# A change to a kernel

A Trainium2 kernel in raw Bass for eight cores. Each change is traced through the code before it is run; then its result is given, and at the end why.

## The inputs

From the reference program:

~~~python
D_MODEL = 1024
BATCH = 8
SEQ = 2048
DEPTH = 4
DEC_BATCH = 8
DEC_SEQ = 64
PAST_LEN = 1024
CHUNK = 64
D_MIX = D_MODEL
D_POOL = D_MIX // 2
D_CONV = D_MIX - D_POOL
POOL_WINDOWS = (2, 4, 8, 16)
N_POOL_GROUPS = len(POOL_WINDOWS)
POOL_GROUP = D_POOL // N_POOL_GROUPS
POOL_STATE = max(POOL_WINDOWS) - 1
N_CONV_HEADS = 8
CONV_HEAD = D_CONV // N_CONV_HEADS
CONV_WIDTH = 3
D_FF = ((8 * D_MODEL // 3 + 127) // 128) * 128
D_IN = D_POOL + 3 * D_CONV
EPS = 1e-6
kernel_name = "hybrid_pool_shortconv_streaming_encoder_step"
def setup_inputs(seed: int = 0) -> dict:
    key = jax.random.key(seed)
    ks = jax.random.split(key, 24)
    f32 = jnp.float32
    def nrm(k, shape, scale):
        return jax.random.normal(k, shape, f32) * scale
    def gain(k, shape):
        return 1.0 + 0.02 * jax.random.normal(k, shape, f32)
    return {
        "x_prompt": nrm(ks[0], (BATCH, SEQ, D_MODEL), 1.0),
        "x_sample": nrm(ks[1], (DEC_BATCH, DEC_SEQ, D_MODEL), 1.0),
        "state_pool": nrm(ks[2], (DEPTH, DEC_BATCH, POOL_STATE, D_POOL), 1.0),
        "state_conv": nrm(ks[3], (DEPTH, DEC_BATCH, CONV_WIDTH - 1, D_CONV), 1.0),
        "state_ffn_conv": nrm(ks[4], (DEPTH, DEC_BATCH, CONV_WIDTH - 1, 2 * D_FF), 1.0),
        "w_in": nrm(ks[5], (DEPTH, D_MODEL, D_IN), D_MODEL ** -0.5),
        "pool_mix": nrm(ks[6], (DEPTH, N_POOL_GROUPS, POOL_GROUP, POOL_GROUP), POOL_GROUP ** -0.5),
        "pool_scale": gain(ks[7], (DEPTH, D_POOL)),
        "conv_w": nrm(ks[8], (DEPTH, CONV_WIDTH, D_CONV), CONV_WIDTH ** -0.5),
        "g_pool_out": gain(ks[9], (DEPTH, D_POOL)),
        "g_conv_out": gain(ks[10], (DEPTH, D_CONV)),
        "w_out": nrm(ks[11], (DEPTH, D_MIX, D_MODEL), D_MIX ** -0.5),
        "g_pre_mix": gain(ks[12], (DEPTH, D_MODEL)),
        "g_post_mix": gain(ks[13], (DEPTH, D_MODEL)),
        "g_pre_ffn": gain(ks[14], (DEPTH, D_MODEL)),
        "g_post_ffn": gain(ks[15], (DEPTH, D_MODEL)),
        "w_up": nrm(ks[16], (DEPTH, D_MODEL, 2 * D_FF), D_MODEL ** -0.5),
        "ffn_conv_w": nrm(ks[17], (DEPTH, CONV_WIDTH, 2 * D_FF), CONV_WIDTH ** -0.5),
        "w_down": nrm(ks[18], (DEPTH, D_FF, D_MODEL), D_FF ** -0.5),
        "g_final": gain(ks[19], (D_MODEL,)),
    }
~~~

## The kernel

This version passes the check below. Parts that the changes do not touch are left out, as marked.

~~~python
import numpy as np
from contextlib import ExitStack
import concourse.bass as bass
import concourse.mybir as mybir
from concourse.bass_utils import run_bass_kernel_spmd
F32 = mybir.dt.float32
BF16 = mybir.dt.bfloat16
ALU = mybir.AluOpType
AF = mybir.ActivationFunctionType
NCORES = 8
L = 4
D = 1024
KT = 8
DFF = 2816
NPAIR = 22
# ... lines 16 to 19 left out
PBANK = 512
ZORDER = (3, 2, 1, 0)
V_PSCALE, V_GPOOL, V_GCONV, V_CW, V_FW = 0, 4, 8, 12, 24
NV_L = 156
NV = L * NV_L
G_PREM, G_POSTM, G_PREF, G_POSTF, G_FIN = 0, 1, 2, 3, 4 * L
# ... lines 26 to 31 left out
    def up(self, key):
        self.n += self.step
        self.at[key] = self.n
        return self.step
# ... lines 36 to 40 left out
    def wait_ge(self, sem, key):
        if self.counting:
            return
        v = sem.at[key]
        if self.seen.get(id(sem), 0) < v:
            self.seen[id(sem)] = v
            self.i.wait_ge(sem.h, v)
# ... lines 48 to 57 left out
    def ap(self, lo, hi, p=128):
        assert 0 <= lo < hi <= self.n, (lo, hi, self.n)
        return self.t[0:p, lo:hi]
# ... lines 61 to 104 left out
NT = 17
HB = 1040
HS = 2080
HW = 2144
NB = 1104
# ... lines 110 to 117 stand in the diff
        return HS, 64
    return (128 * t, 128) if t < 8 else (HB + 128 * (t - 8), 128)
def cat_col(a):
    return a if a < HB else a - HB + 1024
# ... lines 122 to 161 stand in the diff
    return USE_AT[u] % NXS
def writer_of_tile(l, kind, t):
    if kind == "u":
        return (l, "o", t)
    return (l - 1, "d", t) if l else ("i", 0, t)
def unit_no(l, kind, i):
    return l * NU + {"z": 0, "o": 8, "ua": 12, "da": 34, "ub": 45, "db": 67}[kind] + i
def slots_of_units():
    read = []
# ... lines 171 to 177 stand in the diff
    for q in range(NSLOT, L * NU):
        slot.append(slot[read[q - NSLOT]])
    return read, slot
# ... lines 181 to 184 left out
def build_nc():
    nc = bass.Bass("TRN2", target_bir_lowering=False)
    tab = unit_table()
    xp_d = nc.dram_tensor("xp", [SEQ, D], F32, kind="ExternalInput").ap()
    xs_d = nc.dram_tensor("xs", [DSEQ, D], F32, kind="ExternalInput").ap()
# ... lines 190 to 192 left out
    vec_d = nc.dram_tensor("vecs", [128, NV], F32, kind="ExternalInput").ap()
# ... lines 194 to 201 left out
    res_d = nc.dram_tensor("res", [NT, 128, D], F32, kind="Internal").ap()
# ... lines 203 to 205 left out
    with es:
        def sbuf(name, n32):
            return es.enter_context(nc.sbuf_tensor("sb_" + name, [128, n32], F32))
        def sem(name, step=1):
            return Sem(es.enter_context(nc.semaphore(name)), step)
# ... lines 211 to 228 left out
        ps = es.enter_context(nc.psum_tensor("psum_all", [128, 8 * PBANK], F32))
        Z_MM = sem("z_product")
# ... lines 231 to 234 left out
        T_MM = sem("tile_turned_in_psum")
# ... lines 236 to 238 left out
        A_SQ = sem("head_squares")
        A_LN = sem("head_log")
        A_RT = sem("head_roots")
# ... lines 242 to 248 stand in the diff
        D_INIT = sem("constants_set")
        D_VEC = sem("gains_folded")
        D_CU = sem("gated_u")
        D_PO = sem("pooled")
        D_TAP = sem("conv_tap")
        D_MB = sem("conv_gated")
        D_FIN = sem("head_normed")
# ... lines 256 to 261 stand in the diff
        P_ID = sem("identity_set")
        P_HV = sem("pool_history_set")
        P_HC = sem("conv_history_set")
        P_IN = sem("sample_history_set")
        P_LEV = sem("pool_level")
        P_SUM = sem("pool_sum")
        P_KV = sem("pool_rows_kept")
# ... lines 269 to 275 stand in the diff
        X_OUT = [sem("x_out_%d" % k, 16) for k in range(NXS)]
        H_IN = [sem("tile_turned_%d" % k, 16) for k in range(2)]
        G_IN = {k: sem("gain_in_" + k, 16) for k in ("post", "pre")}
        PM_IN = sem("pool_mix_in", 16)
        VEC_IN = sem("vectors_in", 16)
# ... lines 281 to 288 stand in the diff
        hv = [V(b_h, kt * HW // 2, HW, BF16) for kt in range(KT)]
        h3 = b_h[:, :].bitcast(BF16).rearrange("p (k c) -> p k c", k=KT)
        wslot = [V(b_w, s * UNIT // 2, UNIT, BF16) for s in range(NSLOT)]
        gain = {"post": V(b_g, 0, D), "pre": V(b_g, D, D)}
        vec = V(b_vec, 0, NV)
        pmix = V(b_pm, 0, 512, BF16)
        ones128 = V(b_cst, 0, 128, BF16)
        onesblk = V(b_cst, 64, 128, BF16)
# ... lines 297 to 300 left out
        tmp = [V(b_tp, i * D, D) for i in range(2)]
# ... lines 302 to 304 left out
        def take(n, cnt, dt=F32):
            nonlocal o
            w = n if dt == F32 else n // 2
            vs = [V(b_r, o + i * w, n, dt) for i in range(cnt)]
            o += w * cnt
            return vs
        cat_a = take(1024, KT, BF16)
# ... lines 312 to 318 stand in the diff
        sqc = take(368, 2, BF16)
        sqp = take(368, 2, BF16)
        rts = take(736, 2)
# ... lines 322 to 330 left out
        def cat(k, a, n):
            a = cat_col(a)
            return cat_a[k].ap(a, a + n) if a < 1024 else cat_b[k].ap(a - 1024, a - 1024 + n)
# ... lines 334 to 336 left out
        def bank(k, lo, hi, p=128):
            return ps[0:p, k * PBANK + lo:k * PBANK + hi]
        def pair(k, p=128):
            return ps[0:p, k * 2 * PBANK:(k + 1) * 2 * PBANK]
        def ss(u, c, p):
            k = NORM_AT[u] % 8 * 2 + c if c < 2 else 16 + POST_AT[u] % 8 * 2 + c - 2
            return b_ss[0:p, k:k + 1]
        def rows(u):
# ... lines 345 to 360 stand in the diff
                return None
            w = NORMS[i]
# ... lines 363 to 396 left out
        def run_pe(pe):
            held = {}
            def own(k, sem_, key):
                if k in held:
                    pe.wait_ge(*held[k])
                held[k] = (sem_, key)
            def h_ready(l, kind, lo, hi):
                for t in range(NT):
                    a, p = tile_col(t)
                    if a < hi and a + p > lo:
# ... lines 407 to 414 stand in the diff
                for kt in range(KT):
                    m = pe.i.matmul(bank(2 * k + kt // 4, kt % 4 * 128, kt % 4 * 128 + p),
                                    src.ap(kt * 128, kt * 128 + 128, p), ident.ap(0, p, p), start=True, stop=True)
                m.then_inc(T_MM.h, T_MM.up(u))
            def z_product(l, p, m):
                ci, j = PARTS[l][p]
# ... lines 421 to 433 left out
            def pool_mix(l, p):
                ci, j = PARTS[l][p]
                n = ZTILES[ci][1]
                k = 4 + p % 2
                own(k, D_FIN, (l, p, 1))
                pe.wait_ge(PM_IN, l)
                pe.wait_ge(D_PO, (l, p))
                pe.i.matmul(bank(k, 0, n), pmix.ap(j * 128, j * 128 + 128), pooled[p % 2].ap(0, n),
# ... lines 442 to 453 stand in the diff
                a, p = tile_col(t)
                pairs_of[u] = k
                own(2 * k, D_POST, u)
                own(2 * k + 1, D_POST, u)
# ... lines 458 to 464 stand in the diff
                    w = wslot[W_SLOT[q]]
                    for hf in range(2):
# ... lines 467 to 473 left out
            def down_product(u, k, give_back):
                l, _, t = u
                blk, src, base = ("a", act_a, 0) if t < 8 else ("b", act_b, HB)
# ... lines 477 to 511 left out
            def up_product_b(l, i, t_):
# ... lines 513 to 516 left out
                for c, k in enumerate(up_banks[i, t_]):
# ... lines 518 to 520 left out
                    for kt in range(KT):
                        c0 = kt * 256 + t_ * 128
                        m = pe.i.matmul(bank(k, 0, 370), w.ap(c0, c0 + 128), hv[kt].ap(a - 2, a + 368),
                                        start=kt == 0, stop=kt == KT - 1)
                m.then_inc(U_MM.h, U_MM.up((l, "b", i, t_)))
# ... lines 526 to 565 stand in the diff
                for t, k in zip(DB_TILES, DB_PAIRS):
                    down_product((l, "d", t), k, t == DB_TILES[-1])
        ua_pair = {}
        def run_act(act):
            def root(u, which):
                p = rows(u)
                c = 2 if which == "post" else 0
                act.wait_ge(D_INIT, 0)
                act.wait_ge(A_SSQ, (u, which))
                act.i.activation(out=ss(u, c + 1, p), in_=ss(u, c, p), func=AF.Ln,
                                 bias=epsv.ap(0, 1, p)).then_inc(A_TLN.h, A_TLN.up((u, which)))
                act.wait_ge(A_TLN, (u, which))
                act.i.activation(out=ss(u, c + 1, p), in_=ss(u, c + 1, p), func=AF.Exp,
                                 scale=-0.5).then_inc(A_TRT.h, A_TRT.up((u, which)))
            def squares_post(u):
# ... lines 581 to 609 stand in the diff
                act.wait_ge(P_HV, (l, p))
                if p >= 2:
                    act.wait_ge(D_PO, (l, p - 2))
                act.i.activation(out=vb[p % 2].ap(16, 16 + n), in_=bank(0, 0, n),
                                 func=AF.Copy).then_inc(A_Z.h, A_Z.up((l, p, 0)))
                act.wait_ge(Z_MM, (l, p, 1))
                if p >= 2:
# ... lines 617 to 630 stand in the diff
            def newest_tap(l, p):
# ... lines 632 to 650 stand in the diff
                f = up_slot(0, i, t_)
                act.wait_ge(U_MM, (l, "a", i, t_))
                if i >= 2:
                    act.wait_ge(P_GATE, (l, "a", i - 2))
                act.i.activation(out=b_r[:, f:f + 1024], in_=pair(ua_pair[l, i, t_]), func=AF.Copy,
                                 scale=vcol(l, V_FW + 88 + i + NPAIR * t_)).then_inc(A_UT.h, A_UT.up((l, "a", i, t_)))
            def up_taps_b(l, i, t_):
# ... lines 658 to 671 left out
                m.then_inc(A_UT.h, A_UT.up((l, "b", i, t_)))
            def silu(l, blk, i):
                n = NB if blk == "b" else 1024
                f = up_slot(blk == "b", i, 0)
# ... lines 676 to 717 stand in the diff
                    squares_pre((l, "d", t))
                squares_post((l, "d", DA_TILES[-1]))
# ... lines 720 to 730 left out
        def run_dve(dve):
            def pre_norm(u):
                p = rows(u)
                x = xv[slot_of(u)].ap(0, D, p)
                dve.wait_ge(*rooted(u, "pre"))
                g, key = gain_of(u)
                dve.wait_ge(G_IN[g], key)
                if is_final(u):
                    dve.i.scalar_tensor_tensor(x, x, ss(u, 1, p), gain[g].ap(0, D, p), ALU.mult,
                                               ALU.mult).then_inc(D_Y.h, D_Y.up(u))
                else:
                    dve.i.scalar_tensor_tensor(hst[NORM_AT[u] % 2].ap(0, D, p), x, ss(u, 1, p), gain[g].ap(0, D, p),
                                               ALU.mult, ALU.mult).then_inc(D_HST.h, D_HST.up(u))
            def post_norm(u):
                p = rows(u)
                dve.wait_ge(*rooted(u, "post"))
                dve.wait_ge(G_IN["post"], u[:2])
# ... lines 748 to 762 stand in the diff
                                           ALU.add).then_inc(D_TAP.h, D_TAP.up((l, p, 1)))
                dve.wait_ge(D_TAP, (l, p, 1))
                dve.i.scalar_tensor_tensor(c, cu.ap(0, n), vcol(l, V_CW + j), c, ALU.mult,
                                           ALU.add).then_inc(D_TAP.h, D_TAP.up((l, p, 0)))
            def pooling(l, p):
                ci, j = PARTS[l][p]
                n = ZTILES[ci][1]
                dve.wait_ge(P_SUM, (l, p))
                if p >= 2:
                    dve.wait_ge(PM_MM, (l, p - 2))
                dve.i.scalar_tensor_tensor(pooled[p % 2].ap(0, n), Tfin[p % 2].ap(0, n), 1.0 / (2 << j),
                                           vb[p % 2].ap(16, 16 + n), ALU.mult,
# ... lines 775 to 781 stand in the diff
            def head_norm(l, p, pool):
                ci, j = PARTS[l][p]
                a, n = ZTILES[ci]
                dve.wait_ge(A_RT, (l, p))
# ... lines 786 to 792 stand in the diff
                ci, j = PARTS[l][p]
                n = ZTILES[ci][1]
                cu = cub[p % 2]
# ... lines 796 to 838 left out
            for g in range(4):
                w = 2 << g
                dve.i.memset(invc[g].ap(0, 16), 1.0).then_inc(D_INIT.h, D_INIT.up(("inv", g)))
                dve.wait_ge(D_INIT, ("inv", g))
                for t in range(min(w - 1, 16)):
                    dve.i.memset(invc[g].ap(t, t + 1), float(w) / (t + 1))
# ... lines 845 to 890 stand in the diff
                        dve.i.tensor_copy(h3[:, :, HB - 2:HB],
                                          h3[:, :, 1022:1024]).then_inc(D_HALO.h, D_HALO.up(l))
# ... lines 893 to 906 left out
        def run_pool(pool):
            issued = [0]
            def weights(n):
                for _ in range(n):
                    q = issued[0]
                    if q == L * NU:
                        return
                    issued[0] += 1
                    if q >= NSLOT and not pool.counting:
                        pool.wait_ge(*release[READ[q - NSLOT]])
                    k = W_SLOT[q]
                    pool.i.dma_start(out=wslot[k].ap(0, UNIT),
                                     in_=wts_d[unit_source(q)]).then_inc(W_IN[k].h, W_IN[k].up(q))
# ... lines 920 to 923 left out
            def root(u, which):
                p = rows(u)
                c = 2 if which == "post" else 0
                pool.wait_ge(A_SSQ, (u, which))
                pool.i.tensor_tensor(ss(u, c + 1, p), ss(u, c, p), epsv.ap(0, 1, p),
                                     ALU.add).then_inc(P_EPS.h, P_EPS.up((u, which)))
# ... lines 930 to 943 stand in the diff
            def pool_history(l, p):
                ci, j = PARTS[l][p]
# ... lines 946 to 956 left out
            def conv_history(l, p):
                ci, j = PARTS[l][p]
# ... lines 959 to 967 left out
            def keep_pool_rows(l, p):
                ci, j = PARTS[l][p]
# ... lines 970 to 992 left out
            def sums(l, p):
                ci, j = PARTS[l][p]
# ... lines 995 to 1018 left out
            def gate(l, blk, i):
# ... lines 1020 to 1023 left out
                dst = (act_b if blk == "b" else act_a)[i].ap(0, n)
                pool.i.tensor_tensor(dst, b_r[:, g:g + n], b_r[:, v:v + n],
                                     ALU.mult).then_inc(P_GATE.h, P_GATE.up((l, blk, i)))
            pool.wait_ge(D_INIT, "id")
# ... lines 1028 to 1045 stand in the diff
                    sums(l, p)
# ... lines 1047 to 1083 stand in the diff
                    root((l, "d", t), "post")
                    root((l, "d", t), "pre")
                weights(11)
# ... lines 1087 to 1097 left out
        def run_sp(sp):
            def load_gain(slot, row, key):
                sp.i.dma_start(out=gain[slot].ap(0, D), in_=gain_d[row:row + 1, :].broadcast_to([128, D])).then_inc(
                    G_IN[slot].h, G_IN[slot].up(key))
            def load_x(k):
# ... lines 1103 to 1112 left out
                if k < 2 * NT:
                    src = rows_of(u[2], xp_d, xs_d)
                else:
                    src = res_d[u[2], 0:p, :]
                    w = (u[0], "o", u[2]) if u[1] == "d" else (u[0] - 1, "d", u[2])
                    sp.wait_ge(X_OUT[slot_of(w)], w)
                sp.i.dma_start(out=xv[x].ap(0, D, p), in_=src).then_inc(X_IN[x].h, X_IN[x].up(u))
            def store_x(u):
                p, x = rows(u), slot_of(u)
                if is_final(u):
# ... lines 1123 to 1129 stand in the diff
                if u[0] == "i" and USE_AT[u] >= 2:
                    load_x(USE_AT[u] + NXS - 2)
                if u[0] != "i":
                    store_x(u)
                if not is_final(u) and not by_pe(u):
                    sp.wait_ge(D_HST, u)
                    a, p = tile_col(u[2])
                    k = NORM_AT[u] % 2
                    sp.i.dma_start_transpose(out=h3[:, :, a:a + p], in_=hst[k].ap(0, D, p)).then_inc(
                        H_IN[k].h, H_IN[k].up(u))
                if u[0] != "i":
                    load_x(USE_AT[u] + NXS - 2)
            load_x(0)
# ... lines 1143 to 1164 stand in the diff
                    sp.wait_ge(D_POST, (l - 1, "d", DB_TILES[-1]))
                    load_gain("post", 4 * l + G_POSTM, (l, "o"))
                sp.wait_ge(D_HST, last)
# ... lines 1168 to 1252 left out
~~~

## The check

Each version is built for the chip and then run in the instruction-level simulator with its race detector on. The run must end, and the outputs must be finite and agree with the reference within bounds. A version can fail by a data race, a semaphore race, a deadlock, NaN or inf, wrong values, a read of memory that it has not written, or a refusal by the build. The simulator fills memory that was never written with NaN and refuses most reads of bytes that still belong to an earlier tile.

## Change 1, to the kernel above

~~~diff
--- before.py
+++ after.py
@@ -110,8 +110,8 @@
 GAP = 1024
 ZTILES = ((0, 352), (352, 336), (688, 336), (HB, 368), (HB + 368, 368), (HB + 736, 368))
 NPART = 24
-BURST = 12
-TURNED = 6
+FIRST = 6
+TURNED = 8
 NU = 78
 def tile_col(t):
     if t == 16:
@@ -122,40 +122,49 @@
 def parts_of(l):
     if l:
         return [(ci, j) for ci in range(6) for j in ZORDER]
-    first = [(0, 3), (1, 3), (0, 2), (1, 2), (2, 3), (2, 2), (0, 1), (1, 1), (2, 1), (3, 3), (3, 2), (3, 1),
-             (0, 0), (1, 0), (2, 0), (3, 0)]
-    return first + [(ci, j) for ci in (4, 5) for j in ZORDER]
+    return [(ci, j) for j in ZORDER for ci in (0, 1)] + [(ci, j) for ci in range(2, 6) for j in ZORDER]
 PARTS = [parts_of(l) for l in range(L)]
 PART_AT = [{cj: p for p, cj in enumerate(PARTS[l])} for l in range(L)]
-INIT_IN = {0: (3, 4, 5), 2: (6,), 3: (7,), 5: (8,), 6: (9,), 7: (10,), 9: (11,), 10: (12,), 11: (13,), 13: (14,),
-           14: (15,), 15: (16,)}
-def z_late(l, p):
+MIX_STEPS = [(12, 13, 14, 15, 16, 17, 18, 19, 20, 21, 22, 23)] + [(7, 8, 11, 12, 13, 15, 16, 17, 19, 20, 21, 23)] * 3
+NMIX = 12
+UP_STEPS = {1: 12, 2: 13, 3: 14, 4: 15, 5: 16}
+O_FREED = 6
+UP_POSTS = {0: (11,), 2: (12,), 3: (13,), 4: (14,), 5: (15,), 6: (16,)}
+UP_SQUARES = {0: (10,), 1: (11,), 2: (12,), 3: (13,), 4: (14,), 5: (15,), 6: (16,)}
+UP_NORMS = {0: (9, 10), 1: (11,), 2: (12,), 3: (13,), 4: (14,), 5: (15,), 6: (16,)}
+def out_tile(l, p):
+    return [(l, "o", t) for t, s in enumerate(MIX_STEPS[l]) if s == p]
+def out_squares(l, p):
+    return [(l, "o", t) for t in range(NMIX - 2) if MIX_STEPS[l][t + 2] == p]
+def out_norms(l, p):
+    return [(l, "o", t) for t in range(NMIX - 3) if MIX_STEPS[l][t + 3] == p]
+def up_tiles(table, l, i):
+    return [(l, "o", t) for t in table.get(i, ())]
+INIT_STEPS = {2: 6, 3: 7, 4: 8, 5: 9, 6: 10, 7: 11, 8: 12, 9: 13, 10: 14, 11: 15, 12: 16}
+def late_squares(l, p):
     if l == 0:
-        return [("i", 0, t) for t in INIT_IN.get(p, ())]
+        return [("i", 0, INIT_STEPS[p])] if p in INIT_STEPS else []
     return [(l - 1, "d", 15)] if p == 1 else []
-def ua_post(l, i):
-    return [(l, "o", BURST + i)] if BURST + i < NT else []
-def ua_late(l, i):
-    return [(l, "o", BURST + i - 1)] if BURST + i <= NT else []
+def late_norms(l, p):
+    return late_squares(l, p - 1) if p else []
 DA_TILES = tuple(range(8))
 DB_TILES = (16,) + tuple(range(8, 16))
-DB_PAIRS = (1, 2, 3, 0, 1, 2, 0, 1, 3)
+DB_PAIRS = (1, 2, 3, 1, 2, 0, 1, 2, 3)
+UP_PAIRS = (1, 3, 0, 2)
 def norm_order():
-    us = [("i", 0, t) for t in range(3)]
+    us = [("i", 0, t) for t in range(FIRST)]
     for l in range(L):
         for p in range(NPART):
-            us += z_late(l, p)
-        us += [(l, "o", t) for t in range(BURST - 1)]
-        for i in range(NPAIR):
-            us += ua_late(l, i)
+            us += late_squares(l, p)
+        us += [(l, "o", t) for t in range(NT)]
         us += [(l, "d", t) for t in DA_TILES + DB_TILES[:-1]]
     return us + [(L - 1, "d", DB_TILES[-1])]
 NORMS = norm_order()
 NORM_AT = {u: i for i, u in enumerate(NORMS)}
 POSTS = [(l, k, t) for l in range(L) for k in "od" for t in (range(NT) if k == "o" else DA_TILES + DB_TILES)]
 POST_AT = {u: i for i, u in enumerate(POSTS)}
-USES = [("i", 0, t) for t in range(NT)] + POSTS
-USE_AT = {u: i for i, u in enumerate(USES)}
+USES = NORMS
+USE_AT = NORM_AT
 def is_final(u):
     return u[:2] == (L - 1, "d")
 def slot_of(u):
@@ -171,7 +180,7 @@
     for l in range(L):
         z = [unit_no(l, "z", i) for i in range(8)]
         ua = [unit_no(l, "ua", i) for i in range(NPAIR)]
-        read += z + ua[:NT - BURST] + [unit_no(l, "o", i) for i in range(4)] + ua[NT - BURST:]
+        read += z + ua[:O_FREED] + [unit_no(l, "o", i) for i in range(4)] + ua[O_FREED:]
         read += [unit_no(l, "da", i) for i in range(NPAIR // 2)]
         read += [unit_no(l, "ub", i) for i in range(NPAIR)] + [unit_no(l, "db", i) for i in range(NPAIR // 2)]
     slot = list(range(NSLOT))
@@ -242,7 +251,6 @@
         A_SSQ = sem("token_squares")
         A_TLN = sem("token_log")
         A_TRT = sem("token_root")
-        A_HT = sem("turned_tile_copied")
         A_UT = sem("up_newest_tap")
         A_SILU = sem("silu_done")
         A_ST = sem("state_in_psum")
@@ -256,6 +264,7 @@
         D_POST = sem("post_normed")
         D_ADD = sem("residual_added_v")
         D_HST = sem("pre_normed")
+        D_HT = sem("turned_tile_copied")
         D_Y = sem("final_normed")
         D_HALO = sem("halo_copied")
         D_UTAP = sem("up_tap")
@@ -269,7 +278,6 @@
         P_KC = sem("conv_rows_kept")
         P_EPS = sem("token_mean_eps")
         P_RT = sem("token_root_g")
-        P_ADD = sem("residual_added_g")
         P_GATE = sem("gated")
         W_IN = [sem("weights_in_%d" % k, 16) for k in range(NSLOT)]
         X_IN = [sem("x_in_%d" % k, 16) for k in range(NXS)]
@@ -281,8 +289,8 @@
         S_IN = [sem("state_in_%d" % k, 16) for k in range(3)]
         S_OUT = [sem("state_out_%d" % k, 16) for k in range(5)]
         sems = [Z_MM, PM_MM, ST_MM, O_MM, U_MM, T_MM, D_UNIT, A_Z, A_TAP, A_SQ, A_LN, A_RT, A_SSQ, A_TLN, A_TRT,
-                A_HT, A_UT, A_SILU, D_INIT, D_VEC, D_CU, D_PO, D_TAP, D_MB, D_FIN, D_POST, D_ADD, D_HST, D_Y, D_HALO,
-                A_ST, D_UTAP, P_ID, P_HV, P_HC, P_IN, P_LEV, P_SUM, P_KV, P_KC, P_EPS, P_RT, P_ADD, P_GATE, PM_IN,
+                D_HT, A_UT, A_SILU, D_INIT, D_VEC, D_CU, D_PO, D_TAP, D_MB, D_FIN, D_POST, D_ADD, D_HST, D_Y, D_HALO,
+                A_ST, D_UTAP, P_ID, P_HV, P_HC, P_IN, P_LEV, P_SUM, P_KV, P_KC, P_EPS, P_RT, P_GATE, PM_IN,
                 VEC_IN]
         sems += W_IN + X_IN + X_OUT + H_IN + S_IN + S_OUT + list(G_IN.values())
         xv = [V(b_x, i * D, D) for i in range(NXS)]
@@ -312,7 +320,7 @@
         vb = take(384, 2)
         cub = take(370, 2)
         gcs = take(368, 2)
-        ca = take(368, 2)
+        ca = take(368, 3)
         Tk = take(384, 3)
         Tfin = take(368, 2)
         pooled = take(368, 2, BF16)
@@ -345,16 +353,14 @@
             return 64 if u[2] == 16 else 128
         release = {}
         pairs_of = {}
-        def added(u):
-            return (P_ADD, u) if u[1] == "o" and u[2] % 2 else (D_ADD, u)
         def rooted(u, which):
-            if u[0] == "i" or (u[1] == "o" and u[2] < BURST and which == "post"):
+            if u[0] == "i" and u[2] < FIRST:
                 return A_TRT, (u, which)
             return P_RT, (u, which)
         def by_pe(u):
             return u[0] == "i" and u[2] < TURNED
         def turned(u):
-            return (A_HT, u) if by_pe(u) else (H_IN[NORM_AT[u] % 2], u)
+            return (D_HT, u) if by_pe(u) else (H_IN[NORM_AT[u] % 2], u)
         def hst_free(u):
             i = NORM_AT[u] - 2
             if i < 0:
@@ -407,8 +413,8 @@
                         pe.wait_ge(*turned(writer_of_tile(l, kind, t)))
             def turn(u, k):
                 p = rows(u)
-                own(2 * k, A_HT, u)
-                own(2 * k + 1, A_HT, u)
+                own(2 * k, D_HT, u)
+                own(2 * k + 1, D_HT, u)
                 pe.wait_ge(P_ID, 0)
                 pe.wait_ge(D_HST, u)
                 src = hst[NORM_AT[u] % 2]
@@ -442,12 +448,12 @@
                             start=True, stop=True).then_inc(PM_MM.h, PM_MM.up((l, p)))
             def mean_squares(l, p):
                 n = ZTILES[PARTS[l][p][0]][1]
-                own(6, A_LN, (l, p))
-                own(7, A_LN, (l, p))
+                own(0, A_LN, (l, p))
+                own(1, A_LN, (l, p))
                 pe.wait_ge(A_SQ, (l, p, 0))
-                pe.i.matmul(bank(6, 0, n), onesblk.ap(0, 128), sqc[p % 2].ap(0, n), start=True, stop=True)
+                pe.i.matmul(bank(0, 0, n), onesblk.ap(0, 128), sqc[p % 2].ap(0, n), start=True, stop=True)
                 pe.wait_ge(A_SQ, (l, p, 1))
-                pe.i.matmul(bank(7, 0, n), ones128.ap(0, 128), sqp[p % 2].ap(0, n),
+                pe.i.matmul(bank(1, 0, n), ones128.ap(0, 128), sqp[p % 2].ap(0, n),
                             start=True, stop=True).then_inc(ST_MM.h, ST_MM.up((l, p)))
             def out_product(u, k):
                 l, _, t = u
@@ -458,7 +464,7 @@
                 for ci, (za, zn) in enumerate(ZTILES):
                     if za < a + p and za + zn > a:
                         for j in range(4):
-                            pe.wait_ge(D_FIN, (l, PART_AT[l][ci, j], 1))
+                            pe.wait_ge(D_FIN, (l, PART_AT[l][ci, j], 0))
                 for kt in range(KT):
                     q = unit_no(l, "o", kt // 2)
                     pe.wait_ge(W_IN[W_SLOT[q]], q)
@@ -526,40 +532,42 @@
                 if t_:
                     release[q] = (U_MM, (l, "b", i, 1))
             for t in range(3):
-                turn(("i", 0, t), t)
+                turn(("i", 0, t), t + 1)
             for l in range(L):
                 for p in range(NPART):
-                    for m in range(4):
-                        z_product(l, p, m)
-                        if p and m == 2:
-                            pool_mix(l, p - 1)
+                    z_product(l, p, 0)
+                    z_product(l, p, 1)
+                    z_product(l, p, 2)
+                    if p >= 2:
+                        mean_squares(l, p - 2)
                     if p:
-                        mean_squares(l, p - 1)
+                        pool_mix(l, p - 1)
+                    z_product(l, p, 3)
                     if l == 0 and p == 0:
                         turn(("i", 0, 3), 2)
                         turn(("i", 0, 4), 3)
-                        turn(("i", 0, 5), 0)
-                out_product((l, "o", 0), 0)
+                        turn(("i", 0, 5), 2)
+                    for u in late_norms(l, p):
+                        if by_pe(u):
+                            turn(u, 3)
+                    for u in out_tile(l, p):
+                        out_product(u, 3)
+                mean_squares(l, NPART - 2)
                 pool_mix(l, NPART - 1)
-                out_product((l, "o", 1), 1)
-                mean_squares(l, NPART - 1)
-                out_product((l, "o", 2), 0)
-                out_product((l, "o", 3), 1)
-                k = 2
-                for t in range(4, BURST):
-                    out_product((l, "o", t), k)
-                    k = (k + 1) % 4
+                turn_of = 0
                 for i in range(NPAIR):
                     for t_ in range(2):
-                        ua_pair[l, i, t_] = k
+                        ua_pair[l, i, t_] = UP_PAIRS[turn_of % 4]
                         up_product_a(l, i, t_)
-                        k = (k + 1) % 4
-                    for u in ua_post(l, i):
-                        out_product(u, k)
-                        k = (k + 1) % 4
+                        turn_of += 1
+                        if i == 0 and t_ == 0:
+                            mean_squares(l, NPART - 1)
+                    for u in up_tiles({k: (t,) for k, t in UP_STEPS.items()}, l, i):
+                        out_product(u, UP_PAIRS[turn_of % 4])
+                        turn_of += 1
                 for t in DA_TILES:
-                    down_product((l, "d", t), k, t == DA_TILES[-1])
-                    k = (k + 1) % 4
+                    down_product((l, "d", t), UP_PAIRS[turn_of % 4], t == DA_TILES[-1])
+                    turn_of += 1
                 for i in range(NPAIR):
                     up_product_b(l, i, 0)
                     up_product_b(l, i, 1)
@@ -581,29 +589,22 @@
                 p = rows(u)
                 act.wait_ge(O_MM, u)
                 if POST_AT[u] >= 2:
-                    act.wait_ge(*added(POSTS[POST_AT[u] - 2]))
+                    act.wait_ge(D_ADD, POSTS[POST_AT[u] - 2])
                 act.i.activation(out=tmpj[POST_AT[u] % 2].ap(0, D, p), in_=pair(pairs_of[u], p), func=AF.Square,
                                  scale=1.0 / 32, accum_out=ss(u, 2, p)).then_inc(A_SSQ.h, A_SSQ.up((u, "post")))
-                if rooted(u, "post")[0] is A_TRT:
-                    root(u, "post")
             def squares_pre(u):
                 p = rows(u)
                 x = slot_of(u)
                 if u[0] == "i":
                     act.wait_ge(X_IN[x], u)
                 else:
-                    act.wait_ge(*added(u))
+                    act.wait_ge(D_ADD, u)
                 if hst_free(u) is not None:
                     act.wait_ge(*hst_free(u))
                 act.i.activation(out=hst[NORM_AT[u] % 2].ap(0, D, p), in_=xv[x].ap(0, D, p), func=AF.Square,
                                  scale=1.0 / 32, accum_out=ss(u, 0, p)).then_inc(A_SSQ.h, A_SSQ.up((u, "pre")))
                 if rooted(u, "pre")[0] is A_TRT:
                     root(u, "pre")
-            def turned_copy(u, k):
-                a, p = tile_col(u[2])
-                act.wait_ge(T_MM, u)
-                src = pair(k).rearrange("p (k c) -> p k c", k=KT)[:, :, 0:p]
-                act.i.activation(out=h3[:, :, a:a + p], in_=src, func=AF.Copy).then_inc(A_HT.h, A_HT.up(u))
             def z_copies(l, p):
                 n = ZTILES[PARTS[l][p][0]][1]
                 act.wait_ge(Z_MM, (l, p, 0))
@@ -617,14 +618,16 @@
                     act.wait_ge(D_CU, (l, p - 2))
                 act.i.activation(out=gcs[p % 2].ap(0, n), in_=bank(1, 0, n),
                                  func=AF.Copy).then_inc(A_Z.h, A_Z.up((l, p, 1)))
-            def head_squares(l, p):
-                ci, j = PARTS[l][p]
-                n = ZTILES[ci][1]
+            def conv_squares(l, p):
+                n = ZTILES[PARTS[l][p][0]][1]
                 if p >= 2:
                     act.wait_ge(ST_MM, (l, p - 2))
                 act.wait_ge(D_MB, (l, p))
-                act.i.activation(out=sqc[p % 2].ap(0, n), in_=ca[p % 2].ap(0, n),
+                act.i.activation(out=sqc[p % 2].ap(0, n), in_=ca[p % 3].ap(0, n),
                                  func=AF.Square).then_inc(A_SQ.h, A_SQ.up((l, p, 0)))
+            def pool_squares(l, p):
+                ci, j = PARTS[l][p]
+                n = ZTILES[ci][1]
                 act.wait_ge(PM_MM, (l, p))
                 act.i.activation(out=sqp[p % 2].ap(0, n), in_=bank(4 + p % 2, 0, n), func=AF.Square,
                                  scale=vcol(l, V_PSCALE + j)).then_inc(A_SQ.h, A_SQ.up((l, p, 1)))
@@ -632,19 +635,20 @@
                 ci, j = PARTS[l][p]
                 n = ZTILES[ci][1]
                 act.wait_ge(D_CU, (l, p))
-                if p >= 2:
-                    act.wait_ge(D_FIN, (l, p - 2, 0))
-                act.i.activation(out=ca[p % 2].ap(0, n), in_=cub[p % 2].ap(2, 2 + n), func=AF.Copy,
+                if p >= 3:
+                    act.wait_ge(D_FIN, (l, p - 3, 0))
+                act.i.activation(out=ca[p % 3].ap(0, n), in_=cub[p % 2].ap(2, 2 + n), func=AF.Copy,
                                  scale=vcol(l, V_CW + 8 + j)).then_inc(A_TAP.h, A_TAP.up((l, p)))
-            def head_roots(l, p):
+            def head_logs(l, p):
                 n = ZTILES[PARTS[l][p][0]][1]
                 act.wait_ge(ST_MM, (l, p))
                 if p >= 2:
-                    act.wait_ge(D_FIN, (l, p - 2, 1))
-                src = ps[:, 6 * PBANK:8 * PBANK].rearrange("p (b c) -> p b c", c=PBANK)[:, :, 0:n]
-                r = rts[p % 2].ap(0, 2 * n)
-                act.i.activation(out=r.rearrange("p (b c) -> p b c", c=n), in_=src, func=AF.Ln,
+                    act.wait_ge(D_FIN, (l, p - 2, 0))
+                src = ps[:, 0:2 * PBANK].rearrange("p (b c) -> p b c", c=PBANK)[:, :, 0:n]
+                act.i.activation(out=rts[p % 2].ap(0, 2 * n).rearrange("p (b c) -> p b c", c=n), in_=src, func=AF.Ln,
                                  bias=epsv.ap(0, 1)).then_inc(A_LN.h, A_LN.up((l, p)))
+            def head_roots(l, p):
+                r = rts[p % 2].ap(0, 2 * ZTILES[PARTS[l][p][0]][1])
                 act.wait_ge(A_LN, (l, p))
                 act.i.activation(out=r, in_=r, func=AF.Exp, scale=-0.5).then_inc(A_RT.h, A_RT.up((l, p)))
             def up_taps_a(l, i, t_):
@@ -676,42 +680,43 @@
                 act.wait_ge(D_UTAP, (l, blk, i, 0, 1))
                 g = b_r[:, f:f + n]
                 act.i.activation(out=g, in_=g, func=AF.Silu).then_inc(A_SILU.h, A_SILU.up((l, blk, i)))
-            for t in range(3):
+            for t in range(FIRST):
                 squares_pre(("i", 0, t))
-                if t:
-                    turned_copy(("i", 0, t - 1), t - 1)
-            turned_copy(("i", 0, 2), 2)
             act.wait_ge(VEC_IN, 0)
             act.wait_ge(D_INIT, 0)
             for l in range(L):
+                act.wait_ge(VEC_IN, min(l, 1))
                 for p in range(NPART):
+                    if p:
+                        for u in out_tile(l, p - 1):
+                            squares_post(u)
                     z_copies(l, p)
+                    if p >= 2:
+                        head_logs(l, p - 2)
+                    newest_tap(l, p)
+                    if p >= 2:
+                        head_roots(l, p - 2)
                     if p:
-                        head_squares(l, p - 1)
-                    newest_tap(l, p)
-                    for u in z_late(l, p):
+                        conv_squares(l, p - 1)
+                        pool_squares(l, p - 1)
+                    for u in late_squares(l, p) + out_squares(l, p):
                         squares_pre(u)
-                    if l == 0 and p == 0:
-                        turned_copy(("i", 0, 3), 2)
-                        turned_copy(("i", 0, 4), 3)
-                        turned_copy(("i", 0, 5), 0)
-                    if p:
-                        head_roots(l, p - 1)
-                squares_post((l, "o", 0))
-                head_squares(l, NPART - 1)
-                squares_post((l, "o", 1))
-                head_roots(l, NPART - 1)
-                squares_pre((l, "o", 0))
-                for t in range(2, BURST):
-                    squares_post((l, "o", t))
-                    squares_pre((l, "o", t - 1))
+                for u in out_tile(l, NPART - 1):
+                    squares_post(u)
+                head_logs(l, NPART - 2)
+                head_roots(l, NPART - 2)
+                conv_squares(l, NPART - 1)
+                pool_squares(l, NPART - 1)
                 for i in range(NPAIR):
                     up_taps_a(l, i, 0)
+                    if i == 0:
+                        head_logs(l, NPART - 1)
+                        head_roots(l, NPART - 1)
                     up_taps_a(l, i, 1)
                     silu(l, "a", i)
-                    for u in ua_post(l, i):
-                        squares_post(u)
-                    for u in ua_late(l, i):
+                    if i in UP_STEPS:
+                        squares_post((l, "o", UP_STEPS[i]))
+                    for u in up_tiles(UP_SQUARES, l, i):
                         squares_pre(u)
                 for t in DA_TILES[:-1]:
                     squares_post((l, "d", t))
@@ -748,15 +753,19 @@
                 tv = tmp[POST_AT[u] % 2].ap(0, D, p)
                 dve.i.scalar_tensor_tensor(tv, pair(pairs_of[u], p), ss(u, 3, p), gain["post"].ap(0, D, p),
                                            ALU.mult, ALU.mult).then_inc(D_POST.h, D_POST.up(u))
-                if added(u)[0] is D_ADD:
-                    x = xv[slot_of(u)].ap(0, D, p)
-                    dve.wait_ge(X_IN[slot_of(u)], u)
-                    dve.wait_ge(D_POST, u)
-                    dve.i.tensor_tensor(x, x, tv, ALU.add).then_inc(D_ADD.h, D_ADD.up(u))
+                x = xv[slot_of(u)].ap(0, D, p)
+                dve.wait_ge(X_IN[slot_of(u)], u)
+                dve.wait_ge(D_POST, u)
+                dve.i.tensor_tensor(x, x, tv, ALU.add).then_inc(D_ADD.h, D_ADD.up(u))
+            def turned_copy(u, k):
+                a, p = tile_col(u[2])
+                dve.wait_ge(T_MM, u)
+                src = pair(k).rearrange("p (k c) -> p k c", k=KT)[:, :, 0:p]
+                dve.i.tensor_copy(h3[:, :, a:a + p], src).then_inc(D_HT.h, D_HT.up(u))
             def older_taps(l, p):
                 ci, j = PARTS[l][p]
                 n = ZTILES[ci][1]
-                c, cu = ca[p % 2].ap(0, n), cub[p % 2]
+                c, cu = ca[p % 3].ap(0, n), cub[p % 2]
                 dve.wait_ge(A_TAP, (l, p))
                 dve.wait_ge(P_HC, (l, p))
                 dve.i.scalar_tensor_tensor(c, cu.ap(1, 1 + n), vcol(l, V_CW + 4 + j), c, ALU.mult,
@@ -775,7 +784,7 @@
                                            ALU.subtract).then_inc(D_PO.h, D_PO.up((l, p)))
             def conv_gate(l, p):
                 n = ZTILES[PARTS[l][p][0]][1]
-                c = ca[p % 2].ap(0, n)
+                c = ca[p % 3].ap(0, n)
                 dve.wait_ge(Z_MM, (l, p, 3))
                 dve.wait_ge(D_TAP, (l, p, 0))
                 dve.i.tensor_tensor(c, bank(3, 0, n), c, ALU.mult).then_inc(D_MB.h, D_MB.up((l, p)))
@@ -786,7 +795,7 @@
                 if pool:
                     dst, src, g = cat(j, a, n), bank(4 + p % 2, 0, n), V_GPOOL
                 else:
-                    dst, src, g = cat(4 + j, a, n), ca[p % 2].ap(0, n), V_GCONV
+                    dst, src, g = cat(4 + j, a, n), ca[p % 3].ap(0, n), V_GCONV
                 dve.i.scalar_tensor_tensor(dst, src, vcol(l, g + j), rts[p % 2].ap(pool * n, pool * n + n),
                                            ALU.mult, ALU.mult).then_inc(D_FIN.h, D_FIN.up((l, p, pool)))
             def gated_u(l, p):
@@ -845,46 +854,62 @@
             dve.i.memset(h3[:, :, HB + GAP:HS], 0.0)
             dve.i.memset(halfv.ap(0, 1), -0.5)
             dve.i.memset(epsv.ap(0, 1), EPS).then_inc(D_INIT.h, D_INIT.up(0))
-            for t in range(3):
-                pre_norm(("i", 0, t))
+            pre_norm(("i", 0, 0))
+            pre_norm(("i", 0, 1))
+            turned_copy(("i", 0, 0), 1)
+            pre_norm(("i", 0, 2))
+            turned_copy(("i", 0, 1), 2)
+            turned_copy(("i", 0, 2), 3)
+            pre_norm(("i", 0, 3))
+            pre_norm(("i", 0, 4))
+            turned_copy(("i", 0, 3), 2)
+            pre_norm(("i", 0, 5))
+            turned_copy(("i", 0, 4), 3)
+            turned_copy(("i", 0, 5), 2)
             v3 = b_vec[:, :].rearrange("p (l c) -> p l c", l=L)
-            sg = v3[:, :, V_GPOOL:V_GPOOL + 4]
-            dve.wait_ge(VEC_IN, 0)
-            dve.i.tensor_tensor(sg, sg, v3[:, :, V_PSCALE:V_PSCALE + 4], ALU.mult).then_inc(D_VEC.h, D_VEC.up(0))
-            dve.wait_ge(D_VEC, 0)
+            for k, (lo, hi) in enumerate(((0, 1), (1, L))):
+                sg = v3[:, lo:hi, V_GPOOL:V_GPOOL + 4]
+                dve.wait_ge(VEC_IN, k)
+                dve.i.tensor_tensor(sg, sg, v3[:, lo:hi, V_PSCALE:V_PSCALE + 4],
+                                    ALU.mult).then_inc(D_VEC.h, D_VEC.up(k))
+            dve.wait_ge(D_VEC, 1)
             for l in range(L):
                 for p in range(NPART):
                     if p:
                         older_taps(l, p - 1)
+                    if p >= 3:
+                        head_norm(l, p - 3, 1)
+                    if p:
                         pooling(l, p - 1)
                         conv_gate(l, p - 1)
-                    if p >= 2:
-                        head_norm(l, p - 2, 0)
                     gated_u(l, p)
-                    if p >= 2:
-                        head_norm(l, p - 2, 1)
-                    for u in z_late(l, p):
+                    if p:
+                        for u in out_tile(l, p - 1):
+                            post_norm(u)
+                    if p >= 3:
+                        head_norm(l, p - 3, 0)
+                    for u in late_norms(l, p):
+                        pre_norm(u)
+                        if by_pe(u):
+                            turned_copy(u, 3)
+                    for u in out_norms(l, p):
                         pre_norm(u)
                 older_taps(l, NPART - 1)
+                head_norm(l, NPART - 3, 1)
                 pooling(l, NPART - 1)
                 conv_gate(l, NPART - 1)
+                head_norm(l, NPART - 3, 0)
+                head_norm(l, NPART - 2, 1)
                 head_norm(l, NPART - 2, 0)
-                head_norm(l, NPART - 2, 1)
-                post_norm((l, "o", 0))
-                post_norm((l, "o", 1))
-                head_norm(l, NPART - 1, 0)
-                head_norm(l, NPART - 1, 1)
-                pre_norm((l, "o", 0))
-                for t in range(2, BURST):
-                    post_norm((l, "o", t))
-                    pre_norm((l, "o", t - 1))
                 for i in range(NPAIR):
+                    for u in up_tiles(UP_POSTS, l, i):
+                        post_norm(u)
                     up_older_taps_a(l, i, 0)
-                    if i:
-                        for u in ua_post(l, i - 1):
-                            post_norm(u)
+                    if i == 0:
+                        head_norm(l, NPART - 1, 1)
+                        head_norm(l, NPART - 1, 0)
                     up_older_taps_a(l, i, 1)
-                    for u in ua_late(l, i):
+                    for u in up_tiles(UP_NORMS, l, i):
                         pre_norm(u)
                     if i == 2:
                         dve.wait_ge(*turned((l, "o", 7)))
@@ -930,14 +955,6 @@
                 pool.wait_ge(P_EPS, (u, which))
                 pool.i.tensor_tensor(ss(u, c + 1, p), ss(u, c + 1, p), halfv.ap(0, 1, p),
                                      ALU.pow).then_inc(P_RT.h, P_RT.up((u, which)))
-            def add(u):
-                if added(u)[0] is P_ADD:
-                    p = rows(u)
-                    x = xv[slot_of(u)].ap(0, D, p)
-                    pool.wait_ge(X_IN[slot_of(u)], u)
-                    pool.wait_ge(D_POST, u)
-                    pool.i.tensor_tensor(x, x, tmp[POST_AT[u] % 2].ap(0, D, p),
-                                         ALU.add).then_inc(P_ADD.h, P_ADD.up(u))
             def before(l, p):
                 ci, j = PARTS[l][p]
                 return PART_AT[l][ci - 1, j]
@@ -1028,18 +1045,27 @@
             ida = ident.ap(0, 128)
             pool.i.affine_select(ida, ida, [[1, 128]], ALU.is_equal, 0.0, base=0,
                                  channel_multiplier=-1).then_inc(P_ID.h, P_ID.up(0))
-            pool.wait_ge(X_IN[1], ("i", 0, 1))
+            pool.wait_ge(X_IN[0], ("i", 0, 0))
             weights(2)
             pool_history(0, 0)
             conv_history(0, 0)
-            pool.wait_ge(X_IN[4], ("i", 0, 4))
+            pool.wait_ge(X_IN[3], ("i", 0, 3))
             pool_mix_in(0)
             weights(2)
+            pool.wait_ge(X_IN[5], ("i", 0, 5))
+            weights(4)
             for l in range(L):
                 if l:
                     pool_history(l, 0)
                     conv_history(l, 0)
                 for p in range(NPART):
+                    for u in late_norms(l, p):
+                        root(u, "pre")
+                    if p:
+                        for u in out_squares(l, p - 1):
+                            root(u, "pre")
+                        for u in out_tile(l, p - 1):
+                            root(u, "post")
                     keep_pool_rows(l, p)
                     if p + 1 < NPART:
                         pool_history(l, p + 1)
@@ -1047,37 +1073,28 @@
                     keep_conv_rows(l, p)
                     if p + 1 < NPART:
                         conv_history(l, p + 1)
-                    if l == 0 and p == 0:
-                        pool.wait_ge(X_IN[7], ("i", 0, 7))
-                        weights(2)
-                    if l == 0 and p == 3:
-                        weights(6)
-                    if l:
-                        for u in z_late(l, p):
-                            root(u, "pre")
+                    if l == 0 and p == 2:
+                        weights(4)
                     if p > 20:
                         weights(2)
+                for u in out_squares(l, NPART - 1):
+                    root(u, "pre")
+                for u in out_tile(l, NPART - 1):
+                    root(u, "post")
                 weights(2)
-                root((l, "o", 0), "pre")
-                add((l, "o", 1))
-                for t in range(2, BURST):
-                    root((l, "o", t - 1), "pre")
-                    add((l, "o", t))
                 if l + 1 < L:
                     pool_mix_in(l + 1)
-                pool.wait_ge(D_FIN, (l, NPART - 1, 1))
                 for i in range(NPAIR):
                     if i == 15:
                         pool.wait_ge(O_MM, (l, "o", NT - 1))
-                    if i == NT - BURST:
+                    if i == O_FREED:
                         weights(4)
-                    if i:
-                        for u in ua_late(l, i):
-                            add(u)
-                    for u in ua_post(l, i):
-                        root(u, "post")
-                    for u in ua_late(l, i):
+                    if i in UP_STEPS:
+                        root((l, "o", UP_STEPS[i]), "post")
+                    for u in up_tiles(UP_SQUARES, l, i):
                         root(u, "pre")
+                    if i == 0:
+                        pool.wait_ge(D_FIN, (l, NPART - 1, 0))
                     gate(l, "a", i)
                     weights(1)
                 for t in DA_TILES[:-1]:
@@ -1123,7 +1140,7 @@
                     sp.wait_ge(D_Y, u)
                     dst = rows_of(u[2], yp_d, ys_d)
                 else:
-                    sp.wait_ge(*added(u))
+                    sp.wait_ge(D_ADD, u)
                     dst = res_d[u[2], 0:p, :]
                 sp.i.dma_start(out=dst, in_=xv[x].ap(0, D, p)).then_inc(X_OUT[x].h, X_OUT[x].up(u))
             def normed(u):
@@ -1143,22 +1160,22 @@
             load_gain("pre", G_PREM, "i")
             load_x(1)
             load_x(2)
-            sp.wait_ge(W_IN[0], 0)
+            sp.i.dma_start(out=vec.ap(0, NV_L), in_=vec_d[:, 0:NV_L]).then_inc(VEC_IN.h, VEC_IN.up(0))
             load_x(3)
             load_x(4)
             load_x(5)
-            sp.i.dma_start(out=vec.ap(0, NV), in_=vec_d).then_inc(VEC_IN.h, VEC_IN.up(0))
-            sp.wait_ge(W_IN[2], 2)
+            sp.i.dma_start(out=vec.ap(NV_L, NV), in_=vec_d[:, NV_L:NV]).then_inc(VEC_IN.h, VEC_IN.up(1))
+            sp.wait_ge(W_IN[3], 3)
             load_x(6)
             load_x(7)
+            for t in range(FIRST):
+                normed(("i", 0, t))
+            load_gain("post", G_POSTM, (0, "o"))
             for k, (b, d) in enumerate(((b_stp, stp_d), (b_stc, stc_d), (b_uo, stf_d))):
                 sp.i.dma_start(out=b[:, :], in_=d).then_inc(S_IN[k].h, S_IN[k].up(0))
-            load_gain("post", G_POSTM, (0, "o"))
-            for t in range(3):
-                normed(("i", 0, t))
             for l in range(L):
                 for p in range(NPART):
-                    for u in z_late(l, p):
+                    for u in late_squares(l, p):
                         normed(u)
                         last = u
                 if l:
~~~

### Trace

1. Hunks in order.
 - Constants: FIRST = 6, TURNED = 8.
 - `PARTS`, `MIX_STEPS`, `UP_STEPS`: out-projection tiles move into the z loop. `USES = NORMS`.
 - `read` uses `O_FREED`.
 - `A_HT` becomes `D_HT` (DVE); `P_ADD` goes.
 - `ca` gets three buffers.
 - `mean_squares` moves from banks 6,7 to banks 0,1.
 - `out_product` waits on `D_FIN (…, 0)`.
 - PE, ACT, DVE and Pool loops are re-ordered; head norms lag by three parts, pool half first.
 - SP splits the vector load in two, with `VEC_IN` keys 0 and 1.

2. `USES = NORMS`: does the residual slot order change? The old `USES` was init 0..16, then per layer o 0..16, then d in DA, DB order. The new `NORMS` has init 0..5, then 6..16, then o 0..16, d up to tile 14, and `(l-1,"d",15)` first in the next layer through `late_squares` at p=1. The sequence is identical, so slots keep their meaning.

3. `ca` with three buffers. `newest_tap(p)` writes `ca[p % 3]` after `D_FIN (l, p-3, 0)`. The last reader of part p-3 is `head_norm(p-3, 0)`, which itself follows `A_RT` and so `A_SQ`. Closed by that wait. Every printed index became `% 3`.

4. Banks 0,1 shared by z and mean squares. On PE at trip p: z 0, z 1, z 2, `mean_squares(p-2)`, `pool_mix(p-1)`, z 3. `own(0, A_LN, (l, p))` makes the next z 0 wait for the log read. ACT at trip p runs `z_copies(p)`, then `head_logs(p-2)`, which needs `ST_MM (p-2)`. That needs `A_SQ (p-2, ·)`, issued by ACT in trip p-1. No cycle for p=2, for p=12 or for p=23.

5. `D_VEC`, `VEC_IN`: DVE waits keys 0 and 1; ACT waits `VEC_IN, min(l, 1)`. Both loads share one semaphore, and the DMA page of the Trainium skill warns that two DMAs in flight on one semaphore can fill each other's count. Can ACT or DVE pass value 16 early? SP issues the second load after `load_x(3..5)`; part of the body of `load_x` is left out. Whether the simulator calls this a semaphore race is left open here. It stays a possibility, not a certainty.

6. PE turns on pairs 1, 2, 3 with `own(2 * k, D_HT, u)`. Tiles 6 and 7 turn at p=3 and p=4 (`INIT_STEPS` 2 and 3, norms one part later). Parts with ci=2 start at p=8 and read tiles 5..7, so the data comes in time. DVE `pre_norm` precedes its `turned_copy`, and PE's turn waits only on `D_HST` and the previous bank owner. No cycle.

7. Out tiles in the z loop: is every `D_FIN` reachable when PE asks for it?
 - PE runs `out_product(u, 3)` at the end of trip s = `MIX_STEPS[l][t]`. It waits for `D_FIN (l, PART_AT[l][ci, j], 0)` for every ci that overlaps the tile.
 - DVE issues `head_norm(l, q, 0)` in trip q+3, after `gated_u(q+3)` and after `post_norm` of `out_tile(l, q+2)`.
 - With PE at the end of trip s, a tile is safe if its last part q satisfies q ≤ s-3.

8. Layer 0, steps 12..23. Parts 0..7 hold ci 0 and 1, 8..11 ci 2, 12..15 ci 3, 16..19 ci 4.
 - Tile 0: q ≤ 7, s=12, safe. Tile 5 (640..768) reaches ci 2: q=11, s=17, safe.
 - Tile 8: q=15, s=20, safe.
 - Tile 10 starts at HB + 256 = 1296 and ends at 1424; ci 4 starts at HB + 368 = 1408. It overlaps, so q=19; s=22, safe exactly at q+3.
 - Tile 11: q=19, s=23, safe.

9. Layers 1..3, steps `(7, 8, 11, 12, 13, 15, 16, 17, 19, 20, 21, 23)`, parts in ci order with last part 4·ci+3.
 - Tile 0: q=3, s=7, safe. Tile 2 (256..384) reaches ci 1: q=7, s=11, safe.
 - Tile 5: q=11, s=15, safe. Tile 8: q=15, s=19, safe. Tile 9 ends at 1296: q=15, s=20, safe.
 - Tile 10: 1296..1424, `za < a + p` is 1408 < 1424 and holds. It needs (4, 0), the last of `ZORDER`, so q=19, while s=21. The condition 19 ≤ 18 fails.

10. Following tile 10 of layer 1.
 - PE, end of trip 21: waits `D_FIN (1, 19, 0)` before the tile's first matmul, so `O_MM (1, "o", 10)` does not rise.
 - DVE, trip 21 ends with `head_norm(1, 18, 0)`. Trip 22 runs `head_norm(19, 1)`, `pooling`, `conv_gate`, `gated_u(22)`, then `for u in out_tile(l, p - 1): post_norm(u)` with u = (1, "o", 10), and only then `head_norm(l, p - 3, 0)`, which is part 19.
 - `post_norm` waits `rooted(u, "post")`, which is `P_RT`. Pool's `root` waits `A_SSQ (u, "post")`. ACT's `squares_post` waits `act.wait_ge(O_MM, u)`.
 - So `O_MM` needs `D_FIN (19, 0)`, which DVE's program order places behind `post_norm`, which needs `O_MM`. A closed cycle, even without the hidden body of `gated_u`.

11. Could PE's wait be skipped as already seen? `wait_ge` drops a wait only if a value at least as large was waited for. Each layer adds 48 increments to `D_FIN`, in order (0,1), (0,0), (1,1)…; (19,0) of layer 1 is 48 + 40 = 88. The latest earlier PE wait is that of `pool_mix(20)`, for (18,1), which is 48 + 37 = 85. The wait for 88 is emitted and DVE has only reached 87 with (19,1). It blocks.

12. Remaining places. Gate at i=0 waits `D_FIN (l, 23, 0)`; DVE reaches that between the two tap calls, which wait on ACT work not dependent on Pool's gate 0, so no cycle. `up_taps_a(l, 0, 0)` writes `b_r` before the last head norms; `up_slot` and the layout offsets are left out, so overlap cannot be tested. Removed `add` waits went with `P_ADD`; readers now wait `D_ADD`.

13. Weighing. The cycle at layer 1, trip 21 holds on every schedule, as it rests on program order and printed waits. The `VEC_IN` sharing and the `b_r` overlay would be met earlier, in layer 0, but no printed line establishes either as a fault. The forecast is a deadlock: PE, ACT, DVE and Pool stop around output tile 10 of the second layer.

Verdict before the run: it deadlocks (chance of passing: 4 in 100).

### Result

The version deadlocked.

~~~text
DeadlockException: Deadlock detected!
simulate(): machine quiescent with 5 timeline(s) still parked — deadlock:
  Core 0: PE waits for DVE, DVE waits for PE.
  Core 0: PE is stuck at I-18540 (EventSemaphore, just before kernel.py:474): head_normed (Sem124) is 87 and must be >= 88. DVE I-6681 (TensorScalarPtr, kernel.py:799) would add 1, but comes 11 instructions after I-6670, where DVE is stuck; 104 more instructions would add to it.
  Core 0: DVE is stuck at I-6670 (EventSemaphore, just before kernel.py:810): z_product (Sem100) is 184 and must be >= 187. PE I-18565 (Matmult, kernel.py:435) would add 1, but comes 25 instructions after I-18540, where PE is stuck; 199 more instructions would add to it.
  Core 0: PL is stuck at I-10803 (EventSemaphore, just before kernel.py:953): token_squares (Sem112) is 104 and must be >= 105. ACT I-2418 (Activation, kernel.py:593) would add 1, but comes 1 instruction after I-2417, where ACT is stuck; 184 more instructions would add to it.
  Core 0: ACT is stuck at I-2417 (EventSemaphore, just before kernel.py:593): token_tile_product (Sem103) is 44 and must be >= 45. PE I-18556 (Matmult, kernel.py:474) would add 1, but comes 16 instructions after I-18540, where PE is stuck; 91 more instructions would add to it.
  Core 0: SP is stuck at I-361 (EventSemaphore, just before kernel.py:1155): pre_normed (Sem127) is 59 and must be >= 60. DVE I-6702 (TensorScalarPtr, kernel.py:747) would add 1, but comes 32 instructions after I-6670, where DVE is stuck; 76 more instructions would add to it.
~~~

## Trying a fix

Steps 9 to 11 found it: PE's head_normed wait, 87 against 88, is `D_FIN (1, 19, 0)` for tile 10 at step 21; DVE's 187 is `Z_MM` for part 22. Step 22 supplies `s >= q + 3`. Step 5's unordered second `VEC_IN` load is mended by a wait.

~~~diff
--- before.py
+++ after.py
@@ -126,5 +126,5 @@
 PARTS = [parts_of(l) for l in range(L)]
 PART_AT = [{cj: p for p, cj in enumerate(PARTS[l])} for l in range(L)]
-MIX_STEPS = [(12, 13, 14, 15, 16, 17, 18, 19, 20, 21, 22, 23)] + [(7, 8, 11, 12, 13, 15, 16, 17, 19, 20, 21, 23)] * 3
+MIX_STEPS = [(12, 13, 14, 15, 16, 17, 18, 19, 20, 21, 22, 23)] + [(7, 8, 11, 12, 13, 15, 16, 17, 19, 20, 22, 23)] * 3
 NMIX = 12
 UP_STEPS = {1: 12, 2: 13, 3: 14, 4: 15, 5: 16}
@@ -1165,4 +1165,5 @@
             load_x(4)
             load_x(5)
+            sp.wait_ge(VEC_IN, 0)
             sp.i.dma_start(out=vec.ap(NV_L, NV), in_=vec_d[:, NV_L:NV]).then_inc(VEC_IN.h, VEC_IN.up(1))
             sp.wait_ge(W_IN[3], 3)
~~~

At the end of trip 22 PE has issued all of z 22, so DVE can pass `gated_u` and reach `head_norm(19, 0)` with no post norm of tile 10 before it. Steps 20, 22, 23 shift the helpers for tiles 7 and 8 by one trip, and the tail then nearly matches layer 0, which ran. SP's new wait rests only on its own earlier load. A fault hidden in the later layers remains the main risk. Chance of passing: 82 in 100.

The patched version passed the check.

The run confirms that the two hunks together end the deadlock; the patched version was not run on a chip. The first hunk cures the fault. In layers 1 to 3 it moves tile 10 one trip later, and with it the squares of tile 8 and the pre norm of tile 7, which are placed by the same entry. The `VEC_IN` hunk was not tested alone, so its need is not proven. It holds SP's later loads until the first vector load lands; a second semaphore for the second load would keep that overlap.

## Why change 1 failed

The rule comes from the program order of the two loops. For q up to 20, DVE issues `head_norm(l, q, 0)` in trip q + 3, behind `gated_u(l, q + 3)`, so a tile placed at the end of a trip before the last must have its last part at most its step minus 3. The norms of parts 21 to 23 stand after the loop, behind no later `gated_u` of the layer, so at step 23 the bound is sufficient but not shown to be necessary. Before the change every `out_product` stood after the z loop, behind all z products.

A chip would hang as well (not run): the skill page on hangs lists unsatisfiable semaphore waits as a cause.

The trace in hindsight. The forecast was right. Step 9 decided it, and step 11's arithmetic holds. Two side statements are false, and neither changes the verdict. Step 10 says that DVE's trip 21 ends with `head_norm(1, 18, 0)`, but `out_norms(1, 21)` holds tile 7 because `MIX_STEPS[1][10]` is 21 in the failing version, so `pre_norm((1, "o", 7))` comes last in that trip; the message's pre_normed 59 = 17 + 34 + 8 already counts it. Step 6 says that PE's turn waits only on `D_HST` and the previous bank owner, but `turn` also has `pe.wait_ge(P_ID, 0)`. Step 10 closed the cycle through `post_norm`; that link is real, but DVE stopped earlier in the same trip, at the z_product wait, where the body of `gated_u` is left out. Step 7 had already listed both obstacles. Step 4 leaned on the left-out part of `z_product`. The `b_r` overlay (step 12) stands unchanged in the patched version, so the check does not object to it; that says nothing about the chip. The doubt on `VEC_IN` (step 5) was closed by an added wait, so the passing run does not say whether the check would have objected.

To carry over. When work on one engine is moved into another engine's software-pipelined loop, compare for every item the trip of its last producer with the trip where it waits. Count what the producer's queue must pass first in that trip, and do so for each layer's own part order.
